# A change to a kernel

A Trainium2 kernel in Tile. Each change is traced through the code before it is run; then its result is given, and at the end why.

## The inputs

From the reference program:

~~~python
D_MODEL = 1024
BATCH = 1
SEQ = 2048
DEPTH = 1
N_MEM = 256
CONV_WIDTH = D_MODEL // 2
CONV_KERNEL = 31
RET_WIDTH = D_MODEL - CONV_WIDTH
RET_HEADS = 4
RET_HEAD_DIM = RET_WIDTH // RET_HEADS
RET_CHUNK = 128
ROPE_BASE = 10000.0
IN_COLS = 2 * CONV_WIDTH + 4 * RET_WIDTH
SPLITS = (CONV_WIDTH, 2 * CONV_WIDTH, 2 * CONV_WIDTH + RET_WIDTH,
          2 * CONV_WIDTH + 2 * RET_WIDTH, 2 * CONV_WIDTH + 3 * RET_WIDTH)
XATTN_HEADS = 4
XATTN_HEAD_DIM = D_MODEL // XATTN_HEADS
D_FF = 4 * D_MODEL
LN_EPS = 1e-5
DN_ALPHA = (2.0 * DEPTH) ** 0.25
DN_BETA = (8.0 * DEPTH) ** -0.25
kernel_name = "deepnorm_conformer_retention_hybrid"
_first_inputs = setup_inputs
_narrow_inputs = setup_inputs
~~~

The reference program's inputs, by name, type and shape:

~~~text
x: float32 [1, 2048, 1024]
mem: float32 [1, 256, 1024]
w_in: float32 [1, 1024, 3072]
conv_w: float32 [1, 31, 512]
conv_b: float32 [1, 512]
conv_ln_g: float32 [1, 512]
conv_ln_b: float32 [1, 512]
ret_gn_g: float32 [1, 512]
ret_gn_b: float32 [1, 512]
w_out: float32 [1, 1024, 1024]
ln1_g: float32 [1, 1024]
ln1_b: float32 [1, 1024]
w_xq: float32 [1, 1024, 1024]
w_xk: float32 [1, 1024, 1024]
w_xv: float32 [1, 1024, 1024]
w_xo: float32 [1, 1024, 1024]
ln2_g: float32 [1, 1024]
ln2_b: float32 [1, 1024]
w_up: float32 [1, 1024, 4096]
w_down: float32 [1, 4096, 1024]
ln3_g: float32 [1, 1024]
ln3_b: float32 [1, 1024]
~~~

## The kernel

This version passes the check below. Parts that the changes do not touch are left out, as marked.

~~~python
import math
from contextlib import ExitStack
import numpy as np
import concourse.bass as bass
import concourse.tile as tile
from concourse import mybir
from concourse.masks import make_identity
from concourse._compat import with_exitstack
F32 = mybir.dt.float32
F32R = mybir.dt.float32r
AF = mybir.ActivationFunctionType
ALU = mybir.AluOpType
PSUM = bass.MemoryType.PSUM
P = 128
D = 1024
S = 2048
KT = D // P
T = 1024
NH = S // T
CW = 512
TAPS = 31
HEADS = 4
HD = 128
NMEM = 256
XH = 4
DFF = 4096
FT = DFF // P
EPS = 1e-5
ALPHA = 2.0 ** 0.25
BUFS = {"X": 16, "Ya": 10, "Yb": 6, "Z": 8, "R": 4, "B": 2, "Ha": 2, "Hb": 3, "Hc": 3}
@with_exitstack
def hybrid_layer(ctx: ExitStack, tc: tile.TileContext, a: dict, out: bass.AP):
    nc = tc.nc
    pe, dve, act, pool, sp = nc.tensor, nc.vector, nc.scalar, nc.gpsimd, nc.sync
    scratch = ctx.enter_context(tc.tile_pool(name="scratch", bufs=1, space=bass.MemoryType.DRAM))
    cu_d = scratch.tile([4, P, S], F32, name="cu_d")
    rt_d = scratch.tile([4, P, S], F32, name="rt_d")
    x1_d = scratch.tile([S, D], F32, name="x1_d")
    x2_d = scratch.tile([S, D], F32, name="x2_d")
    const = ctx.enter_context(tc.tile_pool(name="const", bufs=1))
    small = ctx.enter_context(tc.tile_pool(name="small", bufs=4))
    slots = ctx.enter_context(tc.tile_pool(name="slots", bufs=1))
    psum = ctx.enter_context(tc.tile_pool(name="psum", bufs=1, space=PSUM))
    def sb(tag, shape, name, dtype=F32):
        return slots.tile(shape, dtype, name=name, tag=tag, bufs=BUFS[tag])
    def pp(name, cols=512):
        return psum.tile([P, cols], F32, name=name, tag="p", bufs=3)
    def pt_(name):
        return psum.tile([P, 512], F32, name=name, tag="t", bufs=1)
    def psm(name, cols=512):
        return psum.tile([P, cols], F32, name=name, tag="s", bufs=2)
    def pw(name):
        return psum.tile([P, 1024], F32, name=name, tag="w", bufs=1)
    last_load = [None]
    def follow(ins, other):
        tc.add_manual_dep(ins.ins, other.ins.name,
                          mybir.DependencyInfo(mybir.DependencyClass.NoSync, mybir.DependencyReason.DATA),
                          reason="load order")
    def load(dst, src):
        i = sp.dma_start(dst, src)
        if last_load[0] is not None:
            follow(i, last_load[0])
        last_load[0] = i
        return i
    ident = const.tile([P, P], F32, name="ident")
    make_identity(nc, ident)
    eps_t = const.tile([P, 1], F32, name="eps_t")
    pool.memset(eps_t, EPS)
    mhalf = const.tile([P, 4], F32, name="mhalf")
    pool.memset(mhalf, -0.5)
    def passes(ps, lhi, llo, rhi, rlo, first, last):
        pe.matmul(ps, lhsT=lhi, rhs=rhi, start=first, stop=False)
        pe.matmul(ps, lhsT=lhi, rhs=rlo, start=False, stop=False)
        return pe.matmul(ps, lhsT=llo, rhs=rhi, start=False, stop=last)
    def lo_pool(lo, raw, hi):
        pool.tensor_tensor(lo, raw, hi.bitcast(F32), op=ALU.subtract)
    def lo_dve(lo, raw, hi):
        dve.tensor_tensor(lo, raw, hi.bitcast(F32), op=ALU.subtract)
    def mean_rstd(src, width):
        n = width // 512
        st = small.tile([P, 2, 6], F32, name="st", tag="st")
        for i in range(n):
            dve.bn_stats(st[:, i, :], src[:, i * 512:(i + 1) * 512])
        mv = small.tile([P, 2], F32, name="mv", tag="mv")
        dve.bn_aggr(mv, st[:, :n, :])
        rs = small.tile([P, 1], F32, name="rs", tag="rs")
        pool.tensor_tensor(rs, mv[:, 1:2], eps_t, op=ALU.add)
        pool.tensor_tensor(rs, rs, mhalf[:, :1], op=ALU.pow)
        return mv, rs
    def layer_norm(z, g, b, dst, fast=False):
        mv, rs = mean_rstd(z, D)
        if fast:
            for n in range(2):
                sl = slice(n * 512, (n + 1) * 512)
                dve.scalar_tensor_tensor(z[:, sl], z[:, sl], mv[:, 0:1], g[:, sl], op0=ALU.subtract, op1=ALU.mult)
                dve.scalar_tensor_tensor(z[:, sl], z[:, sl], rs, b[:, sl], op0=ALU.mult, op1=ALU.add)
                sp.dma_start(dst[:, sl], z[:, sl])
            return None
        nb = small.tile([P, 1], F32, name="nb", tag="nb")
        dve.scalar_tensor_tensor(nb, mv[:, 0:1], -1.0, rs, op0=ALU.mult, op1=ALU.mult)
        act.activation(z, z, AF.Identity, scale=rs, bias=nb)
        pool.tensor_tensor(z, z, g, op=ALU.mult)
        dve.tensor_tensor(z, z, b, op=ALU.add)
        return sp.dma_start(dst, z)
    convw = const.tile([P, 4, TAPS], F32, name="convw")
    convb = const.tile([P, 4], F32, name="convb")
    halo = const.tile([P, 4, TAPS - 1], F32, name="halo")
    mask = const.tile([P, P], F32, name="mask")
    vsc = const.tile([P, HEADS], F32, name="vsc")
    epsn = const.tile([P, HEADS], F32, name="epsn")
    gng = const.tile([P, HEADS], F32, name="gng")
    gnb = const.tile([P, HEADS], F32, name="gnb")
    def load_consts():
        load(convw, a["conv_w"])
        load(convb, a["conv_b"])
        load(mask, a["mask"])
        load(vsc, a["vsc"])
        load(epsn, a["epsn"])
        load(gng, a["ret_gn_g"])
        load(gnb, a["ret_gn_b"])
        dve.tensor_scalar(convw, convw, 0.5, None, op0=ALU.mult)
        dve.tensor_scalar(gng, gng, 0.5, None, op0=ALU.mult)
        dve.tensor_scalar(gnb, gnb, 0.5, None, op0=ALU.mult)
    pending = []
    def pump(n):
        for _ in range(min(n, len(pending))):
            pending.pop(0)()
    def queue_conv(h, c, u):
        state = {}
        def first():
            state["acc"] = pw("cacc")
            dve.tensor_scalar(state["acc"], u[:, 0:T], convw[:, c, 0:1], convb[:, c:c + 1],
                              op0=ALU.mult, op1=ALU.add)
        def tap(k):
            dve.scalar_tensor_tensor(state["acc"], u[:, k:k + T], convw[:, c, k:k + 1],
                                     state["acc"], op0=ALU.mult, op1=ALU.add)
        def last():
            tap(TAPS - 1)
            ev = sb("Z", [P, T], "cev")
            act.copy(ev, state["acc"])
            sp.dma_start(cu_d[c, :, h * T:(h + 1) * T], ev)
        pending.append(first)
        for k in range(1, TAPS - 1):
            pending.append(lambda k=k: tap(k))
        pending.append(last)
    def load_x(h, tb, k):
        raw = sb("R", [P, 2, 512], "xraw")
        t0 = h * T + tb * 512
        load(raw, a["xT"][:, k:k + 2, t0:t0 + 512])
        hi = sb("X", [P, 2, 512], "xhi", F32R)
        lo = sb("X", [P, 2, 512], "xlo", F32R)
        act.copy(hi, raw)
        lo_dve(lo, raw, hi)
        return hi, lo
    def load_w(g, k):
        raw = sb("R", [P, 2, 384], "wraw")
        load(raw, a["w_in"][g][:, k:k + 2, :])
        hi = sb("Ya" if k < 6 else "Yb", [P, 2, 384], "whi", F32R)
        lo = sb("Ya" if k < 4 else "Yb", [P, 2, 384], "wlo", F32R)
        act.copy(hi, raw)
        lo_pool(lo, raw, hi)
        return hi, lo
    cd = [(1.0 - 2.0 ** (-5 - i)) ** P for i in range(HEADS)]
    states = sb("Z", [P, 2, HEADS, P], "states")
    later = []
    def tick(mms, flush=False):
        while later:
            cur = later[:]
            later.clear()
            for fn in cur:
                nxt = fn(mms)
                if nxt is not None:
                    later.append(nxt)
            mms = None
            if not flush:
                break
    def behind(ins, mms, at):
        if mms:
            follow(ins, mms[min(at, len(mms) - 1)])
    def head_tile(h, hd, tt, xs, wg, sg, gn):
        xt = xs[tt // 4]
        tk = slice((tt % 4) * P, (tt % 4 + 1) * P)
        gi = h * (T // P) + tt
        aux = sb("Hc", [P, 4, P], "aux")
        sp.dma_start(aux[:, 0:2, :], a["rope"][gi])
        ps = pp("pjh", 384)
        mms = []
        for k in range(KT):
            xh, xl = xt[k // 2]
            wh, wl = wg[k // 2]
            mms.append(passes(ps, xh[:, k % 2, tk], xl[:, k % 2, tk], wh[:, k % 2, :], wl[:, k % 2, :], k == 0, k == KT - 1))
        qk4 = ps[:, 0:256].rearrange("p (g s d) -> p g s d", g=2, s=2)
        rab = sb("Ha", [P, 512], "rab")
        def v4(t):
            return t.rearrange("p (g s d) -> p g s d", g=2, s=2)
        def tab(i):
            return aux[:, i, :].rearrange("p (s d) -> p s d", s=2).unsqueeze(1).broadcast_to([P, 2, 2, 64])
        dve.tensor_tensor(v4(rab[:, 0:256]), qk4, tab(0), op=ALU.mult)
        dve.tensor_tensor(v4(rab[:, 256:512]), qk4[:, :, ::-1, :], tab(1), op=ALU.mult)
        vt = aux[:, 2, :]
        act.activation(vt, ps[:, 256:384], AF.Copy, scale=vsc[:, hd:hd + 1])
        qkb = sb("Hb", [P, 512], "qkb")
        qk, qkT = qkb[:, 0:256], qkb[:, 256:512]
        pool.tensor_tensor(qk, rab[:, 0:256], rab[:, 256:512], op=ALU.add)
        new, old = states[:, gi % 2, hd, :], states[:, (gi + 1) % 2, hd, :]
        sT = aux[:, 3, :]
        j = tt % 4
        if j == 0:
            gn["yr"] = sb("B", [P, 2, 512], "yr")
            gn["bst"] = small.tile([P, 4, 6], F32, name="bst", tag="bst")
            gn["mv"] = small.tile([P, 4, 2], F32, name="mv4", tag="mv4")
        yr, bst, mv4 = gn["yr"], gn["bst"], gn["mv"]
        ysb = yr[:, 0, :]
        def s1(mms):
            pt = pt_("pt")
            behind(pe.transpose(pt[:, 0:P], qk[:, 0:P], ident), mms, 4)
            pe.transpose(pt[:, P:2 * P], qk[:, P:2 * P], ident)
            act.copy(qkT, pt[:, 0:256])
            psW = psm("psW", P)
            behind(pe.matmul(psW, lhsT=qk[:, P:2 * P], rhs=vt, start=True, stop=True), mms, 5)
            if gi == 0:
                act.copy(new, psW)
            else:
                dve.scalar_tensor_tensor(new, old, cd[hd], psW, op0=ALU.mult, op1=ALU.add)
            psS = psm("psS", P)
            behind(pe.matmul(psS, lhsT=qkT[:, P:2 * P], rhs=qkT[:, 0:P], start=True, stop=True), mms, 7)
            dve.scalar_tensor_tensor(sT, psS, 1.0 / cd[hd], mask, op0=ALU.mult, op1=ALU.mult)
            return s2
        def s2(mms):
            psY = psm("psY", P)
            behind(pe.matmul(psY, lhsT=sT, rhs=vt, start=True, stop=gi == 0), mms, 2)
            if gi:
                pe.matmul(psY, lhsT=qkT[:, 0:P], rhs=old, start=False, stop=True)
            act.copy(ysb[:, j * P:(j + 1) * P], psY)
            dve.bn_stats(bst[:, j, :], ysb[:, j * P:(j + 1) * P])
            dve.bn_aggr(mv4[:, j, :], bst[:, j, :])
            if j < 3:
                return None
            rs4 = small.tile([P, 4], F32, name="rs4", tag="rs4")
            pool.tensor_tensor(rs4, mv4[:, :, 1], epsn[:, hd:hd + 1].broadcast_to([P, 4]), op=ALU.add)
            pool.tensor_tensor(rs4, rs4, mhalf, op=ALU.pow)
            for i in range(4):
                y = ysb[:, i * P:(i + 1) * P]
                dve.tensor_scalar(y, y, mv4[:, i, 0:1], rs4[:, i:i + 1], op0=ALU.subtract, op1=ALU.mult)
            return s3
        def s3(mms):
            pyt = pt_("pyt")
            for i in range(4):
                t = pe.transpose(pyt[:, i * P:(i + 1) * P], ysb[:, i * P:(i + 1) * P], ident)
                if i == 0:
                    behind(t, mms, 1)
            r = yr[:, 1, :]
            act.activation(r, pyt, AF.Identity, scale=gng[:, hd:hd + 1], bias=gnb[:, hd:hd + 1])
            tb = tt // 4
            pool.tensor_tensor(r, r, sg[:, tb * 512:(tb + 1) * 512], op=ALU.mult)
            t0 = h * T + tb * 512
            sp.dma_start(rt_d[hd, :, t0:t0 + 512], r)
        tick(mms)
        later.append(s1)
    KP = range(0, KT, 2)
    groups = [(h, c, part) for h in range(NH) for c in range(4) for part in range(2)]
    wq = {}
    def load_group(i):
        if i < len(groups):
            h, c, part = groups[i]
            wq[i] = [load_w(c + 4 * part, k) for k in KP]
    xs = [[], []]
    wq[0] = []
    for k in KP:
        xs[0].append(load_x(0, 0, k))
        wq[0].append(load_w(0, k))
    load_consts()
    xs[1] = [load_x(0, 1, k) for k in KP]
    load_group(1)
    nxs = None
    for gi, (h, c, part) in enumerate(groups):
        wg = wq.pop(gi)
        if part == 0:
            u = sb("Z", [P, TAPS - 1 + T], "u")
            if h == 0:
                pool.memset(u[:, :TAPS - 1], 0.0)
            else:
                pool.tensor_copy(u[:, :TAPS - 1], halo[:, c, :])
            sg = sb("Z", [P, T], "sg")
            for tb in range(2):
                ps = [pp("pj") for _ in range(3)]
                th = sb("Z", [P, 2, 512], "th")
                o = TAPS - 1 + tb * 512
                mms = []
                def proj(j, k):
                    wh, wl = wg[k // 2]
                    xh, xl = xs[tb][k // 2]
                    w = slice(j * P, (j + 1) * P)
                    mms.append(passes(ps[j], wh[:, k % 2, w], wl[:, k % 2, w], xh[:, k % 2, :], xl[:, k % 2, :],
                                      k == 0, k == KT - 1))
                if gi == 0 and tb == 0:
                    for k in range(KT):
                        for j in (1, 0, 2):
                            proj(j, k)
                else:
                    for j in (1, 0, 2):
                        for k in range(KT):
                            proj(j, k)
                act.activation(th[:, 0, :], ps[1], AF.Tanh, scale=0.5)
                dve.scalar_tensor_tensor(u[:, o:o + 512], th[:, 0, :], 1.0, ps[0], op0=ALU.add, op1=ALU.mult)
                act.activation(th[:, 1, :], ps[2], AF.Tanh, scale=0.5)
                dve.scalar_tensor_tensor(sg[:, tb * 512:(tb + 1) * 512], th[:, 1, :], 1.0, ps[2],
                                         op0=ALU.add, op1=ALU.mult)
                tick(mms)
                if tb == 0:
                    load_group(gi + 2)
                pump(8)
            if h + 1 < NH:
                pool.tensor_copy(halo[:, c, :], u[:, T:T + TAPS - 1])
            pump(TAPS)
            queue_conv(h, c, u)
        else:
            gn = {}
            for tt in range(T // P):
                head_tile(h, c, tt, xs, wg, sg, gn)
                if tt == 3 and c == 3 and h + 1 < NH:
                    nxs = [[load_x(h + 1, tb, k) for k in KP] for tb in range(2)]
                if tt == 3:
                    load_group(gi + 2)
                pump(2)
            if nxs is not None:
                xs, nxs = nxs, None
    wout = {}
    def load_out(k):
        raw = sb("R", [P, D], "worw")
        load(raw, a["w_out"][k])
        hi = sb("X", [P, D], "wohi", F32R)
        lo = sb("X", [P, D], "wolo", F32R)
        act.copy(hi, raw)
        (lo_pool if k % 2 else lo_dve)(lo, raw, hi)
        wout[k] = (hi, lo)
    def bcast(tag, names, width):
        t = sb(tag, [P, len(names), width], "bc_" + names[0])
        for i, n in enumerate(names):
            load(t[:, i, :], a[n].partition_broadcast(P))
        return [t[:, i, :] for i in range(len(names))]
    order = [4, 5, 6, 7, 0, 1, 2, 3]
    for k in order:
        load_out(k)
    clg, clb = bcast("Ya", ["conv_ln_g", "conv_ln_b"], CW)
    blk = {}
    ready = {}
    def prep_b(tt, mms=None):
        if tt % 2 == 0:
            t0 = tt * P
            for nm, src in (("c", cu_d), ("r", rt_d)):
                blk[nm] = sb("Ya", [P, 4, 256], nm + "blk")
                load(blk[nm], src[:, :, t0:t0 + 256].rearrange("c p t -> p c t"))
        cblk, rblk = blk["c"], blk["r"]
        tk = slice((tt % 2) * P, (tt % 2 + 1) * P)
        xr = sb("Z", [P, D], "xr")
        load(xr, a["x"][tt * P:(tt + 1) * P, :])
        hhi = sb("Yb", [P, KT, P], "hhi", F32R)
        hlo = sb("Yb", [P, KT, P], "hlo", F32R)
        act.copy(hhi[:, 4:8, :], rblk[:, :, tk])
        lo_pool(hlo[:, 4:8, :], rblk[:, :, tk], hhi[:, 4:8, :])
        pt = pt_("bt")
        for c in range(4):
            t = pe.transpose(pt[:, c * P:(c + 1) * P], cblk[:, c, tk], ident)
            if c == 0:
                behind(t, mms, 2)
        mv, rs = mean_rstd(pt, CW)
        z = sb("Ha", [P, CW], "z")
        dve.scalar_tensor_tensor(z, pt, mv[:, 0:1], clg, op0=ALU.subtract, op1=ALU.mult)
        dve.scalar_tensor_tensor(z, z, rs, clb, op0=ALU.mult, op1=ALU.add)
        th = sb("Hb", [P, CW], "thb")
        act.activation(th, z, AF.Tanh, scale=0.5)
        dve.scalar_tensor_tensor(z, th, 1.0, z, op0=ALU.add, op1=ALU.mult)
        ready[tt] = (xr, hhi, hlo, z)
    def prep_b2(tt, mms):
        xr, hhi, hlo, z = ready[tt]
        pb = psm("bt2")
        for c in range(4):
            t = pe.transpose(pb[:, c * P:(c + 1) * P], z[:, c * P:(c + 1) * P], ident)
            if c == 0:
                behind(t, mms, 5)
        h2 = hhi[:, 0:4, :].rearrange("p c t -> p (c t)")
        l2 = hlo[:, 0:4, :].rearrange("p c t -> p (c t)")
        act.mul(h2, pb, 0.5)
        dve.scalar_tensor_tensor(l2, pb, 0.5, h2.bitcast(F32), op0=ALU.mult, op1=ALU.subtract)
    def out_b(tt):
        xr, hhi, hlo, _ = ready.pop(tt)
        z1 = sb("Z", [P, D], "z1")
        for n in range(2):
            ps = pp("po")
            sl = slice(n * 512, (n + 1) * 512)
            mms = []
            for i, k in enumerate(order):
                whi, wlo = wout[k]
                mms.append(passes(ps, hhi[:, k, :], hlo[:, k, :], whi[:, sl], wlo[:, sl], i == 0, i == KT - 1))
            if n == 0 and tt + 2 < NT:
                prep_b(tt + 2, mms)
            if n == 0 and tt + 1 < NT and tt >= 1:
                prep_b2(tt + 1, mms)
            dve.scalar_tensor_tensor(z1[:, sl], xr[:, sl], ALPHA, ps, op0=ALU.mult, op1=ALU.add)
        layer_norm(z1, l1g, l1b, x1_d[tt * P:(tt + 1) * P, :])
    NT = S // P
    prep_b(0)
    tick(None, flush=True)
    prep_b2(0, None)
    prep_b(1)
    prep_b2(1, None)
    l1g, l1b = [bcast("B", [n], D)[0] for n in ("ln1_g", "ln1_b")]
    mem = []
    def load_mem():
        for k in range(0, KT, 4):
            raw = sb("R", [P, 4, NMEM], "mraw")
            load(raw, a["memT"][:, k:k + 4, :])
            hi = sb("Ya", [P, 4, NMEM], "mhi", F32R)
            lo = sb("Ya", [P, 4, NMEM], "mlo", F32R)
            act.copy(hi, raw)
            lo_pool(lo, raw, hi)
            mem.append((hi, lo))
    def load_c(w, i, dve_lo):
        raw = sb("R", [P, D], "craw")
        load(raw, a[w][i])
        hi = sb("Yb", [P, D], "chi", F32R)
        lo = sb("Yb", [P, D], "clo", F32R)
        act.copy(hi, raw)
        (lo_dve if dve_lo else lo_pool)(lo, raw, hi)
        return hi, lo
    cw = []
    for tt in range(NT):
        out_b(tt)
        pump(6)
        if tt == 6:
            pump(len(pending))
        if tt == NT - 4:
            load_mem()
            cw.append(load_c("w_xk", 0, False))
    kvT = {}
    for nm, w in (("k", "w_xk"), ("v", "w_xv")):
        tl = []
        for ct in range(KT):
# ... lines 440 to 444 left out
                tl.append((sb("Z", [P, 4, NMEM], "thi", F32R), sb("Z", [P, 4, NMEM], "tlo", F32R)))
# ... lines 446 to 455 left out
    for hd in range(XH):
# ... lines 457 to 460 left out
                qk_t[fp, n] = (sb("X", [P, 2, 512], "qkh", F32R), sb("X", [P, 2, 512], "qkl", F32R))
# ... lines 462 to 473 left out
    def vo_tile(name):
        i = 2 * len(vo) + (name == "vol")
        return sb("Ya" if i < 10 else "Yb", [P, D], name, F32R)
    vh = [[("Ha", "Ha"), ("Hb", "Hc")], [("Hb", "Hb"), ("Hc", "Hc")]]
    for hd in range(XH):
# ... lines 479 to 488 left out
        for n in range(2):
# ... lines 490 to 498 left out
            for mt in range(2):
# ... lines 500 to 505 left out
                act.copy(outs[mt][0][:, sl], ps)
                lo_dve(outs[mt][1][:, sl], ps, outs[mt][0][:, sl])
    stage = {}
    probs = {}
    def d_in(tt, mms):
        xr = sb("Z", [P, D], "xd")
        load(xr, x1_d[tt * P:(tt + 1) * P, :])
        hi = sb("R", [P, KT, P], "dhi", F32R)
        lo = sb("R", [P, KT, P], "dlo", F32R)
        for g in range(2):
            pt = (pt_ if g else psm)("dt")
            for c in range(4):
                o = (g * 4 + c) * P
                t = pe.transpose(pt[:, c * P:(c + 1) * P], xr[:, o:o + P], ident)
                if c == 0:
                    behind(t, mms, 4 * g)
            hs = hi[:, g * 4:(g + 1) * 4, :].rearrange("p c t -> p (c t)")
            act.copy(hs, pt)
            lo_dve(lo[:, g * 4:(g + 1) * 4, :].rearrange("p c t -> p (c t)"), pt, hs)
        stage[tt] = (xr, hi, lo)
    def d_score(tt, n, ps):
        xr, hi, lo = stage[tt]
        mms = []
        sl = slice(n * 512, (n + 1) * 512)
        for k in range(KT):
            qh, ql = qk_t[k // 2, n]
            mms.append(passes(ps[:, sl], hi[:, k, :], lo[:, k, :], qh[:, k % 2, :], ql[:, k % 2, :],
                              k == 0, k == KT - 1))
        return mms
    def d_soft(tt, n, ps, pr, mx, sm):
        sl = slice(n * 512, (n + 1) * 512)
        h2 = slice(2 * n, 2 * n + 2)
        dve.tensor_reduce(mx[:, h2], ps[:, sl].rearrange("p (h m) -> p h m", h=2), op=ALU.max,
                          axis=mybir.AxisListType.X)
        dve.tensor_scalar(mx[:, h2], mx[:, h2], -1.0 / 16.0, None, op0=ALU.mult)
        for i in range(2):
            hd = 2 * n + i
            ms = slice(hd * NMEM, (hd + 1) * NMEM)
            act.activation(pr[:, ms], ps[:, ms], AF.Exp, scale=1.0 / 16.0,
                           bias=mx[:, hd:hd + 1], accum_out=sm[:, hd:hd + 1])
        dve.reciprocal(sm[:, h2], sm[:, h2])
        for i in range(2):
            hd = 2 * n + i
            ms = slice(hd * NMEM, (hd + 1) * NMEM)
            dve.tensor_scalar(pr[:, ms], pr[:, ms], sm[:, hd:hd + 1], None, op0=ALU.mult)
    ph = [[("Ha", "Ha"), ("Hb", "Hb")], [("Hb", "Hc"), ("Hc", "Hc")]]
    def d_probs(tt, mms):
        pr = probs[tt]
        parts = []
        for g in range(2):
            pt = (psm if g else pt_)("dp")
            for c in range(4):
                o = (g * 4 + c) * P
                t = pe.transpose(pt[:, c * P:(c + 1) * P], pr[:, o:o + P], ident)
                if c == 0:
                    behind(t, mms, 4 * g)
            ta, tb_ = ph[tt % 2][g]
            hi = sb(ta, [P, 512], "phi", F32R)
            lo = sb(tb_, [P, 512], "plo", F32R)
            act.copy(hi, pt)
            lo_dve(lo, pt, hi)
            parts.append((hi, lo))
        probs[tt] = parts
    def d_out(tt):
        xr = stage.pop(tt)[0]
        parts = probs.pop(tt)
        z2 = sb("Z", [P, D], "z2")
        for n in range(2):
            ps = pp("po")
            sl = slice(n * 512, (n + 1) * 512)
            for k in range(KT):
                hi, lo = parts[k // 4]
                c = slice((k % 4) * P, (k % 4 + 1) * P)
                passes(ps, hi[:, c], lo[:, c], vo[k][0][:, sl], vo[k][1][:, sl], k == 0, k == KT - 1)
            dve.scalar_tensor_tensor(z2[:, sl], xr[:, sl], ALPHA, ps, op0=ALU.mult, op1=ALU.add)
        return layer_norm(z2, l2g, l2b, x2_d[tt * P:(tt + 1) * P, :])
    d_in(0, None)
    d_in(1, None)
    l2g, l2b = [bcast("B", [n], D)[0] for n in ("ln2_g", "ln2_b")]
    stores = {}
    for tt in range(NT + 1):
        if tt < NT:
            pr = sb("Z", [P, D], "pr")
            sm = small.tile([P, XH], F32, name="sm", tag="sm")
            mx = small.tile([P, XH], F32, name="mx", tag="mx")
            ps = pw("psc")
            mm0 = d_score(tt, 0, ps)
            d_soft(tt, 0, ps, pr, mx, sm)
            if tt >= 1:
                d_probs(tt - 1, mm0)
            mm1 = d_score(tt, 1, ps)
            d_soft(tt, 1, ps, pr, mx, sm)
            probs[tt] = pr
            if tt + 2 < NT:
                d_in(tt + 2, mm1)
        else:
            d_probs(tt - 1, None)
        if tt >= 1:
            stores[tt - 1] = d_out(tt - 1)
    blocks = [[0, 1]] + [list(range(f, f + 3)) for f in range(2, FT, 3)]
    xT = {}
    first_load = [True]
    def eload(dst, src):
        i = load(dst, src)
        if first_load[0]:
            follow(i, stores[NT - 3])
            first_load[0] = False
    def prep(h, tb):
        tl = [(sb("X", [P, 2, 512], "ehi", F32R), sb("X", [P, 2, 512], "elo", F32R)) for _ in KP]
        for i in range(0, 4, 2):
# ... lines 616 to 621 left out
            for kp in range(KT // 2):
                pt = (psm if kp % 2 else pt_)("et")
                p3 = pt.rearrange("p (c t) -> p c t", c=2)
                for c in range(2):
                    for j in range(2):
                        o = (2 * kp + c) * P
                        pe.transpose(p3[:, c, j * P:(j + 1) * P], xr[j][:, o:o + P], ident)
                hs = tl[kp][0][:, :, i * P:(i + 2) * P]
                act.copy(hs, p3)
                lo_dve(tl[kp][1][:, :, i * P:(i + 2) * P], p3, hs)
        xT[h, tb] = tl
    hT = {}
    upw = {}
    def load_up(h, f, tag="Ya"):
        raw = sb("R", [P, D], "uraw")
        eload(raw, a["w_up"][f])
        hi = sb(tag, [P, KT, P], "uhi", F32R)
        lo = sb(tag, [P, KT, P], "ulo", F32R)
        h2, l2 = hi.rearrange("p k m -> p (k m)"), lo.rearrange("p k m -> p (k m)")
        act.copy(h2, raw)
        lo_pool(l2, raw, h2)
        upw[h, f] = (hi, lo)
    def up(h, f, slot):
        hi, lo = upw.pop((h, f))
        if slot < 2:
            th = sb("Yb", [P, 2, 512], "hhi2", F32R)
            tl = sb("Yb", [P, 2, 512], "hlo2", F32R)
# ... lines 649 to 652 left out
        for tb in range(2):
# ... lines 654 to 657 left out
            r = sb("Ha", [P, 512], "rl")
# ... lines 659 to 666 left out
    def load_down(h, f):
        raw = sb("R", [P, D], "nraw")
        eload(raw, a["w_down"][f])
        hi = sb("Ya", [P, D], "nhi", F32R)
        lo = sb("Ya", [P, D], "nlo", F32R)
        act.copy(hi, raw)
        lo_pool(lo, raw, hi)
        wdn[h, f] = (hi, lo)
    acc = {}
    def load_acc(h):
        for tt in range(8):
            t0 = h * T + tt * P
            acc[h, tt] = sb("Z", [P, D], "acc")
            i = sp.dma_start(acc[h, tt], x2_d[t0:t0 + P, :])
            follow(i, stores[NT - 1])
    def down(h, fs, first, last):
        for tt in range(8):
            z = acc[h, tt]
# ... lines 685 to 700 left out
    NB = len(blocks)
    seq = [(h, f, i) for h in range(NH) for fs in blocks for i, f in enumerate(fs)]
# ... lines 703 to 749 left out
_ORDER = ["x", "xT", "memT", "w_in", "conv_w", "conv_b", "conv_ln_g", "conv_ln_b", "ret_gn_g", "ret_gn_b",
          "w_out", "ln1_g", "ln1_b", "w_xq", "w_xk", "w_xv", "w_xo", "ln2_g", "ln2_b", "w_up", "w_down",
          "ln3_g", "ln3_b", "rope", "mask", "vsc", "epsn"]
def kernel(**inputs):
# ... lines 754 to 756 left out
    def tiles(w, cols):
        return w.reshape(KT, P, -1, cols).transpose(2, 1, 0, 3)
    w_in = v["w_in"][0].reshape(KT, P, 6, 4, P)
    groups = [w_in[:, :, [0, 1, 5], c] for c in range(4)] + [w_in[:, :, [2, 3, 4], c] for c in range(4)]
# ... lines 761 to 782 left out
    for n in _ORDER:
        arr = np.ascontiguousarray(lay[n])
        arrays[f"in_{n}_dram"] = arr
        aps[n] = nc.dram_tensor(f"in_{n}_dram", arr.shape, mybir.dt.from_np(arr.dtype), kind="ExternalInput").ap()
    out = nc.dram_tensor("out_0_dram", (S, D), F32, kind="ExternalOutput").ap()
# ... lines 788 to 792 left out
~~~

## The check

Each version is built for the chip and then run in the instruction-level simulator with its race detector on. The run must end, and the outputs must be finite and agree with the reference within bounds. A version can fail by a data race, a semaphore race, a deadlock, NaN or inf, wrong values, a read of memory that it has not written, or a refusal by the build. The simulator fills memory that was never written with NaN and refuses most reads of bytes that still belong to an earlier tile. Tile gives a tile its slot at its first write; tiles of one tag take their slots in the order in which the code first writes them, while other ready work may be reordered; a deadlock over slots is found when the kernel is built.

## Change 1, to the kernel above

~~~diff
--- before.py
+++ after.py
@@ -68,10 +68,29 @@
     pool.memset(eps_t, EPS)
     mhalf = const.tile([P, 4], F32, name="mhalf")
     pool.memset(mhalf, -0.5)
+    pe_last = [None]
+    pinned = [False]
+    def pin(ins):
+        if pinned[0]:
+            if pe_last[0] is not None:
+                follow(ins, pe_last[0])
+            pe_last[0] = ins
+    def matmul(ps, lhsT, rhs, start, stop):
+        pin(pe.matmul(ps, lhsT=lhsT, rhs=rhs, start=start, stop=stop))
+    def transpose(dst, src):
+        pin(pe.transpose(dst, src, ident))
     def passes(ps, lhi, llo, rhi, rlo, first, last):
-        pe.matmul(ps, lhsT=lhi, rhs=rhi, start=first, stop=False)
-        pe.matmul(ps, lhsT=lhi, rhs=rlo, start=False, stop=False)
-        return pe.matmul(ps, lhsT=llo, rhs=rhi, start=False, stop=last)
+        matmul(ps, lhi, rhi, first, False)
+        matmul(ps, lhi, rlo, False, False)
+        matmul(ps, llo, rhi, False, last)
+    def run(units, hooks):
+        hooks = sorted(hooks, key=lambda q: q[0])
+        for i, unit in enumerate(units):
+            while hooks and hooks[0][0] <= i:
+                hooks.pop(0)[1]()
+            unit()
+        for _, fn in hooks:
+            fn()
     def lo_pool(lo, raw, hi):
         pool.tensor_tensor(lo, raw, hi.bitcast(F32), op=ALU.subtract)
     def lo_dve(lo, raw, hi):
@@ -163,32 +182,22 @@
     cd = [(1.0 - 2.0 ** (-5 - i)) ** P for i in range(HEADS)]
     states = sb("Z", [P, 2, HEADS, P], "states")
     later = []
-    def tick(mms, flush=False):
-        while later:
-            cur = later[:]
-            later.clear()
-            for fn in cur:
-                nxt = fn(mms)
-                if nxt is not None:
-                    later.append(nxt)
-            mms = None
-            if not flush:
-                break
-    def behind(ins, mms, at):
-        if mms:
-            follow(ins, mms[min(at, len(mms) - 1)])
-    def head_tile(h, hd, tt, xs, wg, sg, gn):
+    def stages():
+        cur = later[:]
+        later.clear()
+        return cur
+    def head_tile(h, hd, tt, xs, wg, sg, gn, extra):
         xt = xs[tt // 4]
         tk = slice((tt % 4) * P, (tt % 4 + 1) * P)
         gi = h * (T // P) + tt
         aux = sb("Hc", [P, 4, P], "aux")
         sp.dma_start(aux[:, 0:2, :], a["rope"][gi])
         ps = pp("pjh", 384)
-        mms = []
-        for k in range(KT):
+        def unit(k):
             xh, xl = xt[k // 2]
             wh, wl = wg[k // 2]
-            mms.append(passes(ps, xh[:, k % 2, tk], xl[:, k % 2, tk], wh[:, k % 2, :], wl[:, k % 2, :], k == 0, k == KT - 1))
+            passes(ps, xh[:, k % 2, tk], xl[:, k % 2, tk], wh[:, k % 2, :], wl[:, k % 2, :], k == 0, k == KT - 1)
+        run([lambda k=k: unit(k) for k in range(KT)], stages() + extra)
         qk4 = ps[:, 0:256].rearrange("p (g s d) -> p g s d", g=2, s=2)
         rab = sb("Ha", [P, 512], "rab")
         def v4(t):
@@ -211,120 +220,52 @@
             gn["mv"] = small.tile([P, 4, 2], F32, name="mv4", tag="mv4")
         yr, bst, mv4 = gn["yr"], gn["bst"], gn["mv"]
         ysb = yr[:, 0, :]
-        def s1(mms):
+        def s1():
             pt = pt_("pt")
-            behind(pe.transpose(pt[:, 0:P], qk[:, 0:P], ident), mms, 4)
-            pe.transpose(pt[:, P:2 * P], qk[:, P:2 * P], ident)
+            transpose(pt[:, 0:P], qk[:, 0:P])
+            transpose(pt[:, P:2 * P], qk[:, P:2 * P])
             act.copy(qkT, pt[:, 0:256])
             psW = psm("psW", P)
-            behind(pe.matmul(psW, lhsT=qk[:, P:2 * P], rhs=vt, start=True, stop=True), mms, 5)
+            matmul(psW, qk[:, P:2 * P], vt, True, True)
             if gi == 0:
                 act.copy(new, psW)
             else:
                 dve.scalar_tensor_tensor(new, old, cd[hd], psW, op0=ALU.mult, op1=ALU.add)
+        def s2():
             psS = psm("psS", P)
-            behind(pe.matmul(psS, lhsT=qkT[:, P:2 * P], rhs=qkT[:, 0:P], start=True, stop=True), mms, 7)
+            matmul(psS, qkT[:, P:2 * P], qkT[:, 0:P], True, True)
             dve.scalar_tensor_tensor(sT, psS, 1.0 / cd[hd], mask, op0=ALU.mult, op1=ALU.mult)
-            return s2
-        def s2(mms):
+            later.append((2, s3))
+        def s3():
             psY = psm("psY", P)
-            behind(pe.matmul(psY, lhsT=sT, rhs=vt, start=True, stop=gi == 0), mms, 2)
+            matmul(psY, sT, vt, True, gi == 0)
             if gi:
-                pe.matmul(psY, lhsT=qkT[:, 0:P], rhs=old, start=False, stop=True)
+                matmul(psY, qkT[:, 0:P], old, False, True)
             act.copy(ysb[:, j * P:(j + 1) * P], psY)
             dve.bn_stats(bst[:, j, :], ysb[:, j * P:(j + 1) * P])
             dve.bn_aggr(mv4[:, j, :], bst[:, j, :])
             if j < 3:
-                return None
+                return
             rs4 = small.tile([P, 4], F32, name="rs4", tag="rs4")
             pool.tensor_tensor(rs4, mv4[:, :, 1], epsn[:, hd:hd + 1].broadcast_to([P, 4]), op=ALU.add)
             pool.tensor_tensor(rs4, rs4, mhalf, op=ALU.pow)
             for i in range(4):
                 y = ysb[:, i * P:(i + 1) * P]
                 dve.tensor_scalar(y, y, mv4[:, i, 0:1], rs4[:, i:i + 1], op0=ALU.subtract, op1=ALU.mult)
-            return s3
-        def s3(mms):
+            later.append((6, s4))
+        def s4():
             pyt = pt_("pyt")
             for i in range(4):
-                t = pe.transpose(pyt[:, i * P:(i + 1) * P], ysb[:, i * P:(i + 1) * P], ident)
-                if i == 0:
-                    behind(t, mms, 1)
+                transpose(pyt[:, i * P:(i + 1) * P], ysb[:, i * P:(i + 1) * P])
             r = yr[:, 1, :]
             act.activation(r, pyt, AF.Identity, scale=gng[:, hd:hd + 1], bias=gnb[:, hd:hd + 1])
             tb = tt // 4
             pool.tensor_tensor(r, r, sg[:, tb * 512:(tb + 1) * 512], op=ALU.mult)
             t0 = h * T + tb * 512
             sp.dma_start(rt_d[hd, :, t0:t0 + 512], r)
-        tick(mms)
-        later.append(s1)
-    KP = range(0, KT, 2)
-    groups = [(h, c, part) for h in range(NH) for c in range(4) for part in range(2)]
-    wq = {}
-    def load_group(i):
-        if i < len(groups):
-            h, c, part = groups[i]
-            wq[i] = [load_w(c + 4 * part, k) for k in KP]
-    xs = [[], []]
-    wq[0] = []
-    for k in KP:
-        xs[0].append(load_x(0, 0, k))
-        wq[0].append(load_w(0, k))
-    load_consts()
-    xs[1] = [load_x(0, 1, k) for k in KP]
-    load_group(1)
-    nxs = None
-    for gi, (h, c, part) in enumerate(groups):
-        wg = wq.pop(gi)
-        if part == 0:
-            u = sb("Z", [P, TAPS - 1 + T], "u")
-            if h == 0:
-                pool.memset(u[:, :TAPS - 1], 0.0)
-            else:
-                pool.tensor_copy(u[:, :TAPS - 1], halo[:, c, :])
-            sg = sb("Z", [P, T], "sg")
-            for tb in range(2):
-                ps = [pp("pj") for _ in range(3)]
-                th = sb("Z", [P, 2, 512], "th")
-                o = TAPS - 1 + tb * 512
-                mms = []
-                def proj(j, k):
-                    wh, wl = wg[k // 2]
-                    xh, xl = xs[tb][k // 2]
-                    w = slice(j * P, (j + 1) * P)
-                    mms.append(passes(ps[j], wh[:, k % 2, w], wl[:, k % 2, w], xh[:, k % 2, :], xl[:, k % 2, :],
-                                      k == 0, k == KT - 1))
-                if gi == 0 and tb == 0:
-                    for k in range(KT):
-                        for j in (1, 0, 2):
-                            proj(j, k)
-                else:
-                    for j in (1, 0, 2):
-                        for k in range(KT):
-                            proj(j, k)
-                act.activation(th[:, 0, :], ps[1], AF.Tanh, scale=0.5)
-                dve.scalar_tensor_tensor(u[:, o:o + 512], th[:, 0, :], 1.0, ps[0], op0=ALU.add, op1=ALU.mult)
-                act.activation(th[:, 1, :], ps[2], AF.Tanh, scale=0.5)
-                dve.scalar_tensor_tensor(sg[:, tb * 512:(tb + 1) * 512], th[:, 1, :], 1.0, ps[2],
-                                         op0=ALU.add, op1=ALU.mult)
-                tick(mms)
-                if tb == 0:
-                    load_group(gi + 2)
-                pump(8)
-            if h + 1 < NH:
-                pool.tensor_copy(halo[:, c, :], u[:, T:T + TAPS - 1])
-            pump(TAPS)
-            queue_conv(h, c, u)
-        else:
-            gn = {}
-            for tt in range(T // P):
-                head_tile(h, c, tt, xs, wg, sg, gn)
-                if tt == 3 and c == 3 and h + 1 < NH:
-                    nxs = [[load_x(h + 1, tb, k) for k in KP] for tb in range(2)]
-                if tt == 3:
-                    load_group(gi + 2)
-                pump(2)
-            if nxs is not None:
-                xs, nxs = nxs, None
+        later.append((4, s1))
+        later.append((8, s2))
+    NT = S // P
     wout = {}
     def load_out(k):
         raw = sb("R", [P, D], "worw")
@@ -340,30 +281,27 @@
             load(t[:, i, :], a[n].partition_broadcast(P))
         return [t[:, i, :] for i in range(len(names))]
     order = [4, 5, 6, 7, 0, 1, 2, 3]
-    for k in order:
-        load_out(k)
-    clg, clb = bcast("Ya", ["conv_ln_g", "conv_ln_b"], CW)
     blk = {}
     ready = {}
-    def prep_b(tt, mms=None):
+    clgb = []
+    def load_b(tt):
         if tt % 2 == 0:
             t0 = tt * P
             for nm, src in (("c", cu_d), ("r", rt_d)):
-                blk[nm] = sb("Ya", [P, 4, 256], nm + "blk")
-                load(blk[nm], src[:, :, t0:t0 + 256].rearrange("c p t -> p c t"))
-        cblk, rblk = blk["c"], blk["r"]
-        tk = slice((tt % 2) * P, (tt % 2 + 1) * P)
+                blk[nm, tt] = blk[nm, tt + 1] = sb("Ya", [P, 4, 256], nm + "blk")
+                load(blk[nm, tt], src[:, :, t0:t0 + 256].rearrange("c p t -> p c t"))
         xr = sb("Z", [P, D], "xr")
         load(xr, a["x"][tt * P:(tt + 1) * P, :])
+        ready[tt] = [xr]
+    def prep_b(tt):
+        cblk, rblk = blk.pop(("c", tt)), blk.pop(("r", tt))
+        clg, clb = clgb
+        tk = slice((tt % 2) * P, (tt % 2 + 1) * P)
+        pt = pt_("bt")
+        for c in range(4):
+            transpose(pt[:, c * P:(c + 1) * P], cblk[:, c, tk])
         hhi = sb("Yb", [P, KT, P], "hhi", F32R)
         hlo = sb("Yb", [P, KT, P], "hlo", F32R)
-        act.copy(hhi[:, 4:8, :], rblk[:, :, tk])
-        lo_pool(hlo[:, 4:8, :], rblk[:, :, tk], hhi[:, 4:8, :])
-        pt = pt_("bt")
-        for c in range(4):
-            t = pe.transpose(pt[:, c * P:(c + 1) * P], cblk[:, c, tk], ident)
-            if c == 0:
-                behind(t, mms, 2)
         mv, rs = mean_rstd(pt, CW)
         z = sb("Ha", [P, CW], "z")
         dve.scalar_tensor_tensor(z, pt, mv[:, 0:1], clg, op0=ALU.subtract, op1=ALU.mult)
@@ -371,41 +309,46 @@
         th = sb("Hb", [P, CW], "thb")
         act.activation(th, z, AF.Tanh, scale=0.5)
         dve.scalar_tensor_tensor(z, th, 1.0, z, op0=ALU.add, op1=ALU.mult)
-        ready[tt] = (xr, hhi, hlo, z)
-    def prep_b2(tt, mms):
+        act.copy(hhi[:, 4:8, :], rblk[:, :, tk])
+        lo_pool(hlo[:, 4:8, :], rblk[:, :, tk], hhi[:, 4:8, :])
+        ready[tt] += [hhi, hlo, z]
+    def prep_b2(tt):
         xr, hhi, hlo, z = ready[tt]
         pb = psm("bt2")
         for c in range(4):
-            t = pe.transpose(pb[:, c * P:(c + 1) * P], z[:, c * P:(c + 1) * P], ident)
-            if c == 0:
-                behind(t, mms, 5)
+            transpose(pb[:, c * P:(c + 1) * P], z[:, c * P:(c + 1) * P])
         h2 = hhi[:, 0:4, :].rearrange("p c t -> p (c t)")
         l2 = hlo[:, 0:4, :].rearrange("p c t -> p (c t)")
         act.mul(h2, pb, 0.5)
         dve.scalar_tensor_tensor(l2, pb, 0.5, h2.bitcast(F32), op0=ALU.mult, op1=ALU.subtract)
-    def out_b(tt):
+    def out_b(tt, hooks):
         xr, hhi, hlo, _ = ready.pop(tt)
         z1 = sb("Z", [P, D], "z1")
-        for n in range(2):
-            ps = pp("po")
+        ps = [pp("po") for _ in range(2)]
+        def unit(n, i):
             sl = slice(n * 512, (n + 1) * 512)
-            mms = []
-            for i, k in enumerate(order):
-                whi, wlo = wout[k]
-                mms.append(passes(ps, hhi[:, k, :], hlo[:, k, :], whi[:, sl], wlo[:, sl], i == 0, i == KT - 1))
-            if n == 0 and tt + 2 < NT:
-                prep_b(tt + 2, mms)
-            if n == 0 and tt + 1 < NT and tt >= 1:
-                prep_b2(tt + 1, mms)
-            dve.scalar_tensor_tensor(z1[:, sl], xr[:, sl], ALPHA, ps, op0=ALU.mult, op1=ALU.add)
+            k = order[i]
+            whi, wlo = wout[k]
+            passes(ps[n], hhi[:, k, :], hlo[:, k, :], whi[:, sl], wlo[:, sl], i == 0, i == KT - 1)
+            if i == KT - 1:
+                dve.scalar_tensor_tensor(z1[:, sl], xr[:, sl], ALPHA, ps[n], op0=ALU.mult, op1=ALU.add)
+        if tt == 0:
+            seq = [(n, i) for q in range(2) for n in range(2) for i in range(4 * q, 4 * q + 4)]
+        else:
+            seq = [(n, i) for n in range(2) for i in range(KT)]
+        run([lambda q=q: unit(*q) for q in seq], hooks)
         layer_norm(z1, l1g, l1b, x1_d[tt * P:(tt + 1) * P, :])
-    NT = S // P
-    prep_b(0)
-    tick(None, flush=True)
-    prep_b2(0, None)
-    prep_b(1)
-    prep_b2(1, None)
-    l1g, l1b = [bcast("B", [n], D)[0] for n in ("ln1_g", "ln1_b")]
+    def start_b():
+        for k in order[:4]:
+            load_out(k)
+        clgb.extend(bcast("Ya", ["conv_ln_g", "conv_ln_b"], CW))
+        load_b(0)
+        load_b(1)
+        for k in order[4:]:
+            load_out(k)
+    def tail_hooks(tt):
+        return {5: [(5, lambda: prep_b(0))], 6: [(5, lambda: prep_b(1))],
+                7: [(5, lambda: prep_b2(0)), (7, lambda: prep_b2(1))]}.get(tt, [])
     mem = []
     def load_mem():
         for k in range(0, KT, 4):
@@ -424,15 +367,90 @@
         act.copy(hi, raw)
         (lo_dve if dve_lo else lo_pool)(lo, raw, hi)
         return hi, lo
+    KP = range(0, KT, 2)
+    groups = [(h, c, part) for h in range(NH) for c in range(4) for part in range(2)]
+    wq = {}
+    def load_group(i):
+        if i < len(groups):
+            h, c, part = groups[i]
+            wq[i] = [load_w(c + 4 * part, k) for k in KP]
+    xs = [[], []]
+    wq[0] = []
+    for k in KP:
+        xs[0].append(load_x(0, 0, k))
+        wq[0].append(load_w(0, k))
+    load_consts()
+    xs[1] = [load_x(0, 1, k) for k in KP]
+    load_group(1)
+    nxs = None
+    pinned[0] = True
+    for gi, (h, c, part) in enumerate(groups):
+        wg = wq.pop(gi)
+        if part == 0:
+            u = sb("Z", [P, TAPS - 1 + T], "u")
+            if h == 0:
+                pool.memset(u[:, :TAPS - 1], 0.0)
+            else:
+                pool.tensor_copy(u[:, :TAPS - 1], halo[:, c, :])
+            sg = sb("Z", [P, T], "sg")
+            for tb in range(2):
+                ps = [pp("pj") for _ in range(3)]
+                th = sb("Z", [P, 2, 512], "th")
+                o = TAPS - 1 + tb * 512
+                def proj(j, k):
+                    wh, wl = wg[k // 2]
+                    xh, xl = xs[tb][k // 2]
+                    w = slice(j * P, (j + 1) * P)
+                    passes(ps[j], wh[:, k % 2, w], wl[:, k % 2, w], xh[:, k % 2, :], xl[:, k % 2, :],
+                           k == 0, k == KT - 1)
+                if gi == 0 and tb == 0:
+                    seq = [(j, k) for k in range(KT) for j in (1, 0, 2)]
+                else:
+                    seq = [(j, k) for j in (1, 0, 2) for k in range(KT)]
+                run([lambda q=q: proj(*q) for q in seq], stages())
+                act.activation(th[:, 0, :], ps[1], AF.Tanh, scale=0.5)
+                dve.scalar_tensor_tensor(u[:, o:o + 512], th[:, 0, :], 1.0, ps[0], op0=ALU.add, op1=ALU.mult)
+                act.activation(th[:, 1, :], ps[2], AF.Tanh, scale=0.5)
+                dve.scalar_tensor_tensor(sg[:, tb * 512:(tb + 1) * 512], th[:, 1, :], 1.0, ps[2],
+                                         op0=ALU.add, op1=ALU.mult)
+                if tb == 0:
+                    load_group(gi + 2)
+                pump(8)
+            if h + 1 < NH:
+                pool.tensor_copy(halo[:, c, :], u[:, T:T + TAPS - 1])
+            pump(TAPS)
+            queue_conv(h, c, u)
+        else:
+            gn = {}
+            for tt in range(T // P):
+                last = h == NH - 1 and c == 3
+                head_tile(h, c, tt, xs, wg, sg, gn, tail_hooks(tt) if last else [])
+                if last and tt == 4:
+                    start_b()
+                if tt == 3 and c == 3 and h + 1 < NH:
+                    nxs = [[load_x(h + 1, tb, k) for k in KP] for tb in range(2)]
+                if tt == 3:
+                    load_group(gi + 2)
+                pump(2)
+            if nxs is not None:
+                xs, nxs = nxs, None
+    l1g, l1b = [bcast("B", [n], D)[0] for n in ("ln1_g", "ln1_b")]
     cw = []
     for tt in range(NT):
-        out_b(tt)
+        hooks = stages()
+        if tt + 2 < NT:
+            load_b(tt + 2)
+            hooks += [(2, lambda tt=tt: prep_b(tt + 2))]
+        if tt >= 1 and tt + 1 < NT:
+            hooks += [(9, lambda tt=tt: prep_b2(tt + 1))]
+        out_b(tt, hooks)
         pump(6)
         if tt == 6:
             pump(len(pending))
         if tt == NT - 4:
             load_mem()
             cw.append(load_c("w_xk", 0, False))
+    pinned[0] = False
     kvT = {}
     for nm, w in (("k", "w_xk"), ("v", "w_xv")):
         tl = []
@@ -507,31 +525,28 @@
                 lo_dve(outs[mt][1][:, sl], ps, outs[mt][0][:, sl])
     stage = {}
     probs = {}
-    def d_in(tt, mms):
+    def d_load(tt):
         xr = sb("Z", [P, D], "xd")
         load(xr, x1_d[tt * P:(tt + 1) * P, :])
         hi = sb("R", [P, KT, P], "dhi", F32R)
         lo = sb("R", [P, KT, P], "dlo", F32R)
-        for g in range(2):
-            pt = (pt_ if g else psm)("dt")
-            for c in range(4):
-                o = (g * 4 + c) * P
-                t = pe.transpose(pt[:, c * P:(c + 1) * P], xr[:, o:o + P], ident)
-                if c == 0:
-                    behind(t, mms, 4 * g)
-            hs = hi[:, g * 4:(g + 1) * 4, :].rearrange("p c t -> p (c t)")
-            act.copy(hs, pt)
-            lo_dve(lo[:, g * 4:(g + 1) * 4, :].rearrange("p c t -> p (c t)"), pt, hs)
         stage[tt] = (xr, hi, lo)
-    def d_score(tt, n, ps):
+    def d_in(tt, g):
         xr, hi, lo = stage[tt]
-        mms = []
+        pt = (pt_ if g else psm)("dt")
+        for c in range(4):
+            o = (g * 4 + c) * P
+            transpose(pt[:, c * P:(c + 1) * P], xr[:, o:o + P])
+        hs = hi[:, g * 4:(g + 1) * 4, :].rearrange("p c t -> p (c t)")
+        act.copy(hs, pt)
+        lo_dve(lo[:, g * 4:(g + 1) * 4, :].rearrange("p c t -> p (c t)"), pt, hs)
+    def d_score(tt, n, ps, hooks):
+        xr, hi, lo = stage[tt]
         sl = slice(n * 512, (n + 1) * 512)
-        for k in range(KT):
+        def unit(k):
             qh, ql = qk_t[k // 2, n]
-            mms.append(passes(ps[:, sl], hi[:, k, :], lo[:, k, :], qh[:, k % 2, :], ql[:, k % 2, :],
-                              k == 0, k == KT - 1))
-        return mms
+            passes(ps[:, sl], hi[:, k, :], lo[:, k, :], qh[:, k % 2, :], ql[:, k % 2, :], k == 0, k == KT - 1)
+        run([lambda k=k: unit(k) for k in range(KT)], hooks)
     def d_soft(tt, n, ps, pr, mx, sm):
         sl = slice(n * 512, (n + 1) * 512)
         h2 = slice(2 * n, 2 * n + 2)
@@ -549,26 +564,21 @@
             ms = slice(hd * NMEM, (hd + 1) * NMEM)
             dve.tensor_scalar(pr[:, ms], pr[:, ms], sm[:, hd:hd + 1], None, op0=ALU.mult)
     ph = [[("Ha", "Ha"), ("Hb", "Hb")], [("Hb", "Hc"), ("Hc", "Hc")]]
-    def d_probs(tt, mms):
-        pr = probs[tt]
-        parts = []
-        for g in range(2):
-            pt = (psm if g else pt_)("dp")
-            for c in range(4):
-                o = (g * 4 + c) * P
-                t = pe.transpose(pt[:, c * P:(c + 1) * P], pr[:, o:o + P], ident)
-                if c == 0:
-                    behind(t, mms, 4 * g)
-            ta, tb_ = ph[tt % 2][g]
-            hi = sb(ta, [P, 512], "phi", F32R)
-            lo = sb(tb_, [P, 512], "plo", F32R)
-            act.copy(hi, pt)
-            lo_dve(lo, pt, hi)
-            parts.append((hi, lo))
-        probs[tt] = parts
+    def d_probs(tt, g):
+        pr, parts = probs[tt]
+        pt = (psm if g else pt_)("dp")
+        for c in range(4):
+            o = (g * 4 + c) * P
+            transpose(pt[:, c * P:(c + 1) * P], pr[:, o:o + P])
+        ta, tb_ = ph[tt % 2][g]
+        hi = sb(ta, [P, 512], "phi", F32R)
+        lo = sb(tb_, [P, 512], "plo", F32R)
+        act.copy(hi, pt)
+        lo_dve(lo, pt, hi)
+        parts.append((hi, lo))
     def d_out(tt):
         xr = stage.pop(tt)[0]
-        parts = probs.pop(tt)
+        parts = probs.pop(tt)[1]
         z2 = sb("Z", [P, D], "z2")
         for n in range(2):
             ps = pp("po")
@@ -579,29 +589,34 @@
                 passes(ps, hi[:, c], lo[:, c], vo[k][0][:, sl], vo[k][1][:, sl], k == 0, k == KT - 1)
             dve.scalar_tensor_tensor(z2[:, sl], xr[:, sl], ALPHA, ps, op0=ALU.mult, op1=ALU.add)
         return layer_norm(z2, l2g, l2b, x2_d[tt * P:(tt + 1) * P, :])
-    d_in(0, None)
-    d_in(1, None)
+    for tt in range(2):
+        d_load(tt)
+        for g in range(2):
+            d_in(tt, g)
     l2g, l2b = [bcast("B", [n], D)[0] for n in ("ln2_g", "ln2_b")]
     stores = {}
+    pinned[0] = True
     for tt in range(NT + 1):
+        ph0 = [(3, lambda: d_probs(tt - 1, 0)), (5, lambda: d_probs(tt - 1, 1))] if tt else []
         if tt < NT:
             pr = sb("Z", [P, D], "pr")
             sm = small.tile([P, XH], F32, name="sm", tag="sm")
             mx = small.tile([P, XH], F32, name="mx", tag="mx")
             ps = pw("psc")
-            mm0 = d_score(tt, 0, ps)
+            d_score(tt, 0, ps, ph0)
             d_soft(tt, 0, ps, pr, mx, sm)
-            if tt >= 1:
-                d_probs(tt - 1, mm0)
-            mm1 = d_score(tt, 1, ps)
+            hooks = []
+            if tt + 2 < NT:
+                d_load(tt + 2)
+                hooks = [(3, lambda: d_in(tt + 2, 0)), (5, lambda: d_in(tt + 2, 1))]
+            d_score(tt, 1, ps, hooks)
             d_soft(tt, 1, ps, pr, mx, sm)
-            probs[tt] = pr
-            if tt + 2 < NT:
-                d_in(tt + 2, mm1)
+            probs[tt] = (pr, [])
         else:
-            d_probs(tt - 1, None)
+            run([], ph0)
         if tt >= 1:
             stores[tt - 1] = d_out(tt - 1)
+    pinned[0] = False
     blocks = [[0, 1]] + [list(range(f, f + 3)) for f in range(2, FT, 3)]
     xT = {}
     first_load = [True]
@@ -625,7 +640,7 @@
                 for c in range(2):
                     for j in range(2):
                         o = (2 * kp + c) * P
-                        pe.transpose(p3[:, c, j * P:(j + 1) * P], xr[j][:, o:o + P], ident)
+                        transpose(p3[:, c, j * P:(j + 1) * P], xr[j][:, o:o + P])
                 hs = tl[kp][0][:, :, i * P:(i + 2) * P]
                 act.copy(hs, p3)
                 lo_dve(tl[kp][1][:, :, i * P:(i + 2) * P], p3, hs)
~~~

### Trace

1. The diff, in order.
 - New `pin`, `matmul` and `transpose`: while `pinned[0]` holds, each PE instruction follows the previous one by a NoSync edge. `run` places hooks before unit `i`.
 - `tick` and `behind` give way to `stages()`. `head_tile` gets `extra`, and s1, s2, s3, s4 run at positions 4, 8, 2, 6 (tags t, s, B).
 - Phase B: `load_b` (Ya, Z), `prep_b` (t, Yb, Ha, Hb), `prep_b2` (s) and `out_b` with hooks. `start_b` runs after head tile 4 of the last group. `tail_hooks` puts `prep_b(0)` in tile 5, `prep_b(1)` in tile 6, and `prep_b2(0)` and `prep_b2(1)` in tile 7.
 - The group loop moves down, pinned. The `out_b` loop is pinned too.
 - Phase D: `d_in(tt, g)` and `d_probs(tt, g)` run as hooks. `prep` uses `transpose`.
 - `BUFS` is unchanged: X 16, Ya 10, Yb 6, Z 8, R 4, B 2, Ha 2, Hb 3, Hc 3.

2. Stage order. After tile tt, `later` holds s3 of tile tt-1 (appended when its s2 ran), then (4, s1) and (8, s2) of tile tt. Tile 0 of a group: s1 comes in tile 1 before unit 4, s2 after unit 7, s3 in tile 2 before unit 2. Tile 3 (j = 3): s1 and s2 in tile 4, s3 in tile 5, s4 in tile 6 before unit 6. Tile 7 of the last group: s1 and s2 in `out_b(0)`, s3 in `out_b(1)`, s4 in `out_b(2)`. Each stage reads values captured by its own call. Nothing is dropped.

3. Do the DRAM reads come after their writes in code? `load_b(0)` reads tokens 0 to 255 of `cu_d` and `rt_d`, written in the h = 0 half; the conv of (0, 3) finishes by group 8's pumps. `load_b(8)` is issued at tt = 6. The last conv has 31 steps, 16 pumped in group 15, and 6 per `out_b` finish it at tt = 2. The last `rt_d` store (tokens 1536 to 2047) is s4 in `out_b(2)`, before `load_b(12)` at tt = 10. The accesses are ordered by tile dependencies.

4. X and R in `start_b`. The first four `load_out` calls take 8 X slots, those of `xs[0]`, whose last reader is tile 3. The other four need the `xs[1]` slots, free after tile 7's units. Their four raws hold the four R slots meanwhile, and nothing before tile 7's end wants R, as `load_group(17)` does nothing. This closes.

5. Ya and Yb. Groups 14 and 15 hold 5 Ya and 3 Yb each. `clg`/`clb` plus two blocks take 3 of group 14's 5 Ya. In Yb, `prep_b(0)` takes two of group 14's three. `prep_b(1)` gets the third for `hhi`, and its `hlo` needs one from group 15. The first of those, `wlo` for k = 4, has its last read in unit 5 of tile 7. `prep_b2(1)` stands before unit 7, and units 6 and 7 do not need tag s, so that wait ends provided PE reaches unit 5 of tile 7.

6. Tag Ha, 2 slots. Writers in these tiles are `rab = sb("Ha", [P, 512], "rab")`, whose first write is a DVE multiply placed after `run(...)` in the tile, and `z = sb("Ha", [P, CW], "z")` in `prep_b`, inside the hooks. The last group's first writes in code order:
 - tile 4: rab(4)
 - tile 5: z(0) before unit 5, then rab(5)
 - tile 6: z(1) before unit 5, then rab(6)
 - tile 7: rab(7) after its run.

 rab(tt) is freed by `pool.tensor_tensor(qk, rab[:, 0:256], rab[:, 256:512], op=ALU.add)`. z(i) is freed only by the four transposes of `prep_b2(i)`, both in tile 7: `7: [(5, lambda: prep_b2(0)), (7, lambda: prep_b2(1))]`.

7. Occupancy by hand. At tile 5, rab(3) is gone, so z(0) takes slot A. rab(4) frees slot B, rab(5) takes it, and its pool add frees it. At tile 6, z(1) takes slot B. Now rab(6) wants a slot: A holds z(0), B holds z(1). Can z(1) come later than rab(6)? No: both have tag Ha and z(1) is first written earlier in the code. So rab(6) waits for the `prep_b2(0)` transposes.

8. Can PE reach those transposes? Tile 7's hooks are s3 of tile 5 at 2, s1 of tile 6 at 4, `prep_b2(0)` at 5, `prep_b2(1)` at 7, s2 of tile 6 at 8. s1 of tile 6 starts with `transpose(pt[:, 0:P], qk[:, 0:P])`, where `qk` of tile 6 is the sum from rab(6). `pinned[0] = True` stands before the group loop, so `follow(ins, pe_last[0])` puts each PE instruction behind the one before. `prep_b2(0)` therefore cannot be scheduled ahead of s1 of tile 6.

9. The cycle: rab(6) needs slot A; slot A needs the transposes of z(0); by the pin chain these need the transpose of qk(6); qk(6) needs rab(6). Could another edge break it? The hook sort uses the key, and 4 < 5. Ha has exactly 2 slots, and `BUFS` is not in the diff. Full-width z is one tile per `prep_b`, each in its own slot. In the old code `prep_b(0)` came after all head tiles, and `prep_b(1)` after the flush and `prep_b2(0)`, so no rab stood between two live z tiles.

10. Does step 5 still stand? It needed PE to reach unit 5 of tile 7, but step 9 stops PE at s1, before unit 4. The Yb wait is then unmet as well, as a consequence and not as a separate fault.

11. Remaining places. In the `out_b` loop, `prep_b(2)` at position 2 needs an Ha slot with z(0) and z(1) past their transposes, so it would be free. Tag t has one slot: in tile 6 the order is s1 `pt`, `bt`, `pyt`, each released by ACT or DVE reads that wait on nothing later. In phase D the lambdas close over `tt` but run in the same iteration; `probs[tt - 1]` is set one trip earlier. The copies in `d_in(tt + 2, 0)` wait for R slots of tile tt, whose `hi` and `lo` are last read by `d_score(tt, 1)`, while `d_in(tt + 2, 0)` stands at position 3 inside that same run. R has 4 slots: tiles tt and tt+1 hold all of them, and tile tt+2 needs two that tt frees only after unit 7. The transposes write PSUM tags s and t: one s tile and one t tile waiting on the copies, with no later PSUM user before unit 7. PE itself does not wait, so this closes.

12. Ranking. The cycle over Ha in the last group's tiles 6 and 7 depends on slot counts, on the order of first writes within the tag, on data dependencies and on the forced PE order, so it holds on every schedule and should appear when slots are assigned at build, before any value exists. No earlier fault was found. The forecast is a deadlock.

Verdict before the run: it deadlocks (chance of passing: 4 in 100).

### Result

The version deadlocked.

~~~text
DeadlockException: Deadlock detected!
Tile hlo_5542 (needed by I-5557, InstTensorTensor from kernel.py::95) is waiting for a slot of tag 'Yb' of pool 'slots' (bufs=6); all of that tag's slots are held by hhi_5468, hhi_5541, hlo_5469, whi_4680, wlo_4675, wlo_4681.
Tile rab_5578 (needed by I-5579, InstTensorTensor from kernel.py::207) is waiting for a slot of tag 'Ha' of pool 'slots' (bufs=2); all of that tag's slots are held by z_5477, z_5550.
Tile bc_ln1_b_5653 (needed by I-5654, InstDMACopy from kernel.py::60) is waiting for a slot of tag 'B' of pool 'slots' (bufs=2); all of that tag's slots are held by bc_ln1_g_5651, yr_5361.
Tile wohi_5413 (needed by I-5415, InstTensorCopy from kernel.py::275) is waiting for a slot of tag 'X' of pool 'slots' (bufs=16); all of that tag's slots are held by wohi_5366, wohi_5372, wohi_5378, wohi_5384, wohi_5401, wohi_5407, wolo_5367, wolo_5373, wolo_5379, wolo_5385, wolo_5402, wolo_5408, xhi_2628, xhi_2634, xlo_2629, xlo_2635.
If the tiles on a line above must be live at the same time, raise bufs= for their tag or give some of them another tag.
  line 803, in kernel: with tile.TileContext(nc) as tc:
~~~

## Trying a fix

Steps 6 to 9 found the Ha fault: `rab_5578` waits while `z_5477` and `z_5550` hold both slots. The B line shows another closed wait: `bc_ln1_b_5653` needs `yr_5361`, freed by s4 in `out_b(2)`, while `load` chains `load_b(2)` behind it. Yb and X waits follow tile 7's stall.

~~~diff
--- before.py
+++ after.py
@@ -276,8 +276,8 @@
         (lo_pool if k % 2 else lo_dve)(lo, raw, hi)
         wout[k] = (hi, lo)
-    def bcast(tag, names, width):
+    def bcast(tag, names, width, issue=load):
         t = sb(tag, [P, len(names), width], "bc_" + names[0])
         for i, n in enumerate(names):
-            load(t[:, i, :], a[n].partition_broadcast(P))
+            issue(t[:, i, :], a[n].partition_broadcast(P))
         return [t[:, i, :] for i in range(len(names))]
     order = [4, 5, 6, 7, 0, 1, 2, 3]
@@ -348,6 +348,7 @@
             load_out(k)
     def tail_hooks(tt):
-        return {5: [(5, lambda: prep_b(0))], 6: [(5, lambda: prep_b(1))],
-                7: [(5, lambda: prep_b2(0)), (7, lambda: prep_b2(1))]}.get(tt, [])
+        return {5: [(5, lambda: prep_b(0))],
+                6: [(5, lambda: prep_b2(0)), (5, lambda: prep_b(1))],
+                7: [(7, lambda: prep_b2(1))]}.get(tt, [])
     mem = []
     def load_mem():
@@ -435,5 +436,5 @@
             if nxs is not None:
                 xs, nxs = nxs, None
-    l1g, l1b = [bcast("B", [n], D)[0] for n in ("ln1_g", "ln1_b")]
+    l1g, l1b = [bcast("B", [n], D, sp.dma_start)[0] for n in ("ln1_g", "ln1_b")]
     cw = []
     for tt in range(NT):
~~~

In tile 6 the transposes of z(0) now precede z(1), so rab(6) always finds an Ha slot. The ln1 loads leave the chain, so `load_b(2)` no longer waits for `yr`. The new risk is Z: three z1 tiles wait for `l1b` until s4 in `out_b(2)`. With sg, u, xr(2), xr(3) and xr(4) that makes 8 of 8, and `cev` comes after xr(2) is freed. No buffer grows. The left-out phases remain the main doubt. Chance of passing: 82 in 100.

The patched version passed the check.

The pass confirms that both waits end with no larger `BUFS` entry; the move of `prep_b2(0)` and the change to the ln1 loads were not run separately, so neither is proven alone, and the patched version was not run on a chip. The patch cures the fault for the check. It gives up part of the distance between `prep_b(0)` and `prep_b2(0)`, and the ln1 loads' place in the load chain. If the ln1 loads stayed in the chain ahead of `load_b(2)`, with two B slots, s4 of tile 7 would have to come before the transposes of `prep_b(2)` in `out_b(0)`; moving it only to `out_b(1)` would leave the cycle. That was not run.

## Why change 1 failed

Two rules decide the case. A tile keeps its slot until its last access, read or write, has run, so that access may not stand, in an order the code forces, behind work that needs the same slot. Trace steps 6 to 9 apply this to Ha and the PE order.

The second rule is the same for loads. A load that waits for a slot holds back each load that `load` chains behind it. The ln1 pair needs both B slots, and the later `yr` is last read by s4 in `out_b(2)`. PE reaches that s4 only after the transposes of `prep_b(2)`, which read a block whose load was chained behind `l1b`.

Before the change, `prep_b(0)` came after all head tiles, and `tick(None, flush=True)` emptied the stages before the ln1 loads were written. No z tile stood among the `rab` tiles, and no `yr` reader was still to come.

On a chip. The build stops while the instructions are being ordered, so no program exists and nothing reaches a chip.

The trace in hindsight. The forecast of a deadlock was right, and steps 6 to 9 decided it. Step 5's Yb count and step 4's account of X hold as well.

The gap is tag B: step 1 lists it, yet no later step counts its two slots or joins step 2's s4 in `out_b(2)` with the ln1 loads and the load chain. Step 11's phase D code stands unchanged in the patched version, which passed, so its finding that those waits end held in the check.

To carry over. When a change fixes the order of all PE instructions and moves work into earlier loops, walk each tag slot by slot. Check that the instruction freeing a slot does not stand, in the forced PE or load order, behind one that needs the waiting tile.
